# Two-block trunk with gated FFNs, SSD mixer and short convolution

A Trainium2 kernel in Tile, and a series of changes to it. Each change is traced through the code, then its result is given.

The kernel keeps the residual stream `x` transposed in SBUF and streams all projection weights through `Weights`, which loads units by DMA and splits each into an `F32R` high part on ScalarE and a low part on VectorE. TensorE accumulates the products of high and low parts in PSUM tiles from `single` and `pair`; VectorE and ScalarE read them out, apply norms and activations, and add residuals. In `ssd`, `dt_path` computes a softplus, `decay_path` turns `ac` into cumulative decays, and the steps in `SSD_STEPS` process two chunks of 128 tokens, with a state passed from the first to the second. The framework derives semaphores from the accesses to each tile, and `behind` adds ordering edges without semaphores. The final norm multiplies the stream, transposed back to token rows, by a per-token factor before the output DMA.

## The inputs

The reference program's inputs, by name, type and shape:

~~~text
x: float32 [1, 256, 1024]
norm_w: float32 [2, 3, 1024]
ffn_w_gate: float32 [2, 2, 1024, 2816]
ffn_w_up: float32 [2, 2, 1024, 2816]
ffn_w_down: float32 [2, 2, 2816, 1024]
ssd_w_in: float32 [1, 1024, 5152]
ssd_conv_w: float32 [1, 4, 3072]
ssd_conv_b: float32 [1, 3072]
ssd_dt_bias: float32 [1, 32]
ssd_a_log: float32 [1, 32]
ssd_d: float32 [1, 32]
ssd_norm_w: float32 [1, 2048]
ssd_w_out: float32 [1, 2048, 1024]
sc_w_in: float32 [1, 1024, 3072]
sc_conv_w: float32 [1, 3, 1024]
sc_w_out: float32 [1, 1024, 1024]
final_norm_w: float32 [1024]
~~~

## The kernel

This version passes the check below.

~~~python
from contextlib import ExitStack
import numpy as np
import concourse.bacc as bacc
import concourse.bass as bass
import concourse.tile as tile
from concourse import mybir
from concourse._compat import with_exitstack
from concourse.bass_utils import run_bass_kernel_spmd
F32 = mybir.dt.float32
F32R = mybir.dt.float32r
AF = mybir.ActivationFunctionType
ALU = mybir.AluOpType
P = 128
T = 256
D = 1024
DFF = 2816
KD = D // P
KF = DFF // P
NH = 32
DI = 2048
EPS = 1e-5
UNIT = 8 * P
C_NORM = 0
C_FINAL = C_NORM + 48
C_SSDN = C_FINAL + 8
C_CW = C_SSDN + 16
C_CB = C_CW + 96
C_SCW = C_CB + 24
C_DSK = C_SCW + 24
C_DTB = C_DSK + 16
C_ALOG = C_DTB + 32
C_ALL = C_ALOG + 32
def tile_order():
    o = []
    def col(a, c, ks, w=P):
        o.extend((a, k * P, c, w) for k in ks)
    def heads(cols, nk, last):
        for a, c in cols:
            col(a, c, range(nk - last))
        for a, c in cols:
            col(a, c, range(nk - last, nk))
    def ffn(i, j, first=False):
        g, u, d = f"gate{i}{j}", f"up{i}{j}", f"down{i}{j}"
        if first:
            for k in range(KD):
                col(g, 0, [k])
                col(u, 0, [k])
        else:
            heads([(g, 0), (u, 0)], KD, 2)
        for m in range(1, KF):
            col(g, m * P, range(KD))
            col(u, m * P, range(KD))
        heads([(d, 0), (d, P)], KF, 2)
        for m in range(2, KD):
            col(d, m * P, range(KF))
    ffn(0, 0, True)
    s = "ssd_in"
    b0, c0 = DI + DI, DI + DI + 512
    heads([(s, b0), (s, c0)], KD, 1)
    col(s, DI + 3072, range(KD), NH)
    for g in range(1, 4):
        col(s, b0 + g * P, range(KD))
        col(s, c0 + g * P, range(KD))
    for step in SSD_STEPS:
        kind, h = step[0], int(step[1])
        if kind in "xz":
            col(s, (DI if kind == "x" else 0) + (2 * h + int(step[2])) * P, range(KD))
        if kind == "o":
            for k, m in out_order(h, int(step[2])):
                col("ssd_out", m * P, [k])
    ffn(0, 1)
    ffn(1, 0)
    s = "sc_in"
    heads([(s, 0), (s, D), (s, 2 * D)], KD, 2)
    for m in range(1, KD):
        for b in range(3):
            col(s, b * D + m * P, range(KD))
    heads([("sc_out", 0), ("sc_out", P)], KD, 2)
    for m in range(2, KD):
        col("sc_out", m * P, range(KD))
    ffn(1, 1)
    return o
SSD_STEPS = (
    "d0 d1 x00 x01 z00 x10 x11 c0 z01 d2 x20 x21 t0 c1 x30 x31 z10 d3 x40 x41 t1 z11 x50 x51 c2 "
    "x60 x61 c3 x70 x71 "
    "e0 z20 u0 e1 z21 u1 y0 t2 z30 e2 z31 u2 y1 t3 z40 e3 z41 u3 n0 y2 t4 z50 r0 e4 z51 u4 y3 t5 "
    "o00 e5 o01 u5 n1 o02 y4 t6 z60 r1 e6 z61 u6 y5 o03 t7 z70 e7 z71 u7 n2 o10 y6 o11 r2 y7 o12 o13 "
    "n3 o20 o21 r3 o22 o23 o30 o31 o32 o33"
).split()
SILU_TILES = 4
RELU_HEADS = 2
def out_order(g, q):
    ks = range(4 * g, 4 * g + 4)
    if g < 3:
        return [(ks[q], m) for m in range(KD)]
    return [(k, m) for k in ks for m in (2 * q, 2 * q + 1)]
def units():
    us, cur, w, cap = [], [], 0, 2 * P
    for t in tile_order():
        if w + t[3] > cap:
            us.append(cur)
            cur, w = [], 0
            cap = 2 * P if len(us) < KD else UNIT
        cur.append(t)
        w += t[3]
    us.append(cur)
    return us
class Weights:
    LOOK = 2
    RAW = 5
    def __init__(self, nc, pool, flat, us):
        self.nc, self.pool, self.flat, self.us = nc, pool, flat, us
        self.raw, self.parts = {}, {}
        self.loaded = self.split_to = self.cur = self.idx = 0
        self.off = 0
    def load(self):
        u = self.loaded
        w = sum(t[3] for t in self.us[u])
        r = self.pool.tile([P, UNIT], F32, tag="raw", name=f"raw{u}", bufs=self.RAW)
        src = self.flat[self.off : self.off + P * w].rearrange("(p c) -> p c", p=P)
        self.nc.sync.dma_start(r[:, :w], src)
        self.off += P * w
        self.raw[u] = (r, w)
        self.loaded += 1
    def split(self):
        u = self.split_to
        while self.loaded <= min(u + self.RAW - 1, len(self.us) - 1):
            self.load()
        r, w = self.raw.pop(u)
        hi = self.pool.tile([P, UNIT], F32R, tag="whi", name=f"whi{u}", bufs=self.LOOK + 2)
        lo = self.pool.tile([P, UNIT], F32R, tag="wlo", name=f"wlo{u}", bufs=self.LOOK + 2)
        self.nc.scalar.copy(hi[:, :w], r[:, :w])
        self.nc.vector.tensor_sub(lo[:, :w], r[:, :w], hi[:, :w].bitcast(F32))
        self.parts[u] = (hi, lo)
        self.split_to += 1
    def next(self, a, r0, c0):
        if self.idx == len(self.us[self.cur]):
            self.parts.pop(self.cur)
            self.cur += 1
            self.idx = 0
        while self.split_to <= min(self.cur + self.LOOK, len(self.us) - 1):
            self.split()
        u = self.us[self.cur]
        t = u[self.idx]
        assert t[:3] == (a, r0, c0), (t, a, r0, c0)
        o = sum(x[3] for x in u[: self.idx])
        self.idx += 1
        hi, lo = self.parts[self.cur]
        return hi[:, o : o + t[3]], lo[:, o : o + t[3]]
@with_exitstack
def trunk(ctx: ExitStack, tc: tile.TileContext, xT, flat, par, cst, out):
    nc = tc.nc
    vec, act, pe = nc.vector, nc.scalar, nc.tensor
    const = ctx.enter_context(tc.tile_pool(name="const", bufs=1))
    wp = ctx.enter_context(tc.tile_pool(name="wp", bufs=2))
    big = ctx.enter_context(tc.tile_pool(name="big", bufs=1))
    tmp = ctx.enter_context(tc.tile_pool(name="tmp", bufs=2))
    psum = ctx.enter_context(tc.tile_pool(name="psum", bufs=1, space=bass.MemoryType.PSUM))
    dram = ctx.enter_context(tc.tile_pool(name="dram", bufs=1, space=bass.MemoryType.DRAM))
    W = Weights(nc, wp, flat, units())
    xa = const.tile([P, KD + KD * T], F32, tag="x", name="x")
    x = xa[:, KD:].rearrange("p (k t) -> p k t", k=KD)
    pr = const.tile([P, C_ALL], F32, tag="pr", name="pr")
    cs = const.tile([P, 3, P], F32, tag="cs", name="cs")
    meanD = const.tile([P, P], F32, tag="meanD", name="meanD")
    vec.memset(meanD, 1.0 / D)
    epst = const.tile([P, 1], F32, tag="eps", name="eps")
    vec.memset(epst, EPS)
    cuts = [0] + [KD + k * T for k in (1, 2, 4, 6, 8)]
    for a, b in zip(cuts, cuts[1:]):
        W.load()
        nc.sync.dma_start(xa[:, a:b], xT[:, a:b])
    nc.sync.dma_start(pr, par)
    nc.sync.dma_start(cs, cst)
    ident, tri, tris = cs[:, 0], cs[:, 1], cs[:, 2]
    ones = const.tile([P, 2], F32, tag="ones", name="ones")
    vec.memset(ones, 1.0)
    mhalf = const.tile([P, 2], F32, tag="mhalf", name="mhalf")
    vec.memset(mhalf, -0.5)
    def c(i):
        return pr[:, i : i + 1]
    n = [0]
    def nm(s):
        n[0] += 1
        return f"{s}_{n[0]}"
    def pair():
        return psum.tile([P, 2, 512], F32, tag="pp", name=nm("pp"), bufs=2)
    def single():
        return psum.tile([P, 512], F32, tag="ps", name=nm("ps"), bufs=4)
    def sb(tag, shape, bufs=2, dt=F32):
        return tmp.tile(shape, dt, tag=tag, name=nm(tag), bufs=bufs)
    def behind(i, first):
        if first is not None:
            tc.add_manual_dep(
                i.ins, first.ins.name,
                mybir.DependencyInfo(mybir.DependencyClass.NoSync, mybir.DependencyReason.DATA),
                reason="order",
            )
        return i
    def mm(ps, a, k, col, xs, first, last):
        hi, lo = W.next(a, k * P, col)
        if last:
            pe.matmul(ps[:, :T], lo, xs[:, 0], start=False, stop=False)
        pe.matmul(ps, hi, xs.rearrange("p a t -> p (a t)"), start=first, stop=last)
        if not last:
            pe.matmul(ps[:, :T], lo, xs[:, 0], start=False, stop=False)
    def mm3(ps, a, k, col, xs, first, last):
        hi, lo = W.next(a, k * P, col)
        pe.matmul(ps, hi, xs[:, 0], start=first, stop=False)
        pe.matmul(ps, hi, xs[:, 1], start=False, stop=False)
        trail.append(pe.matmul(ps, lo, xs[:, 0], start=False, stop=last))
    trail = []
    def run(f, tgts, nk, xs, last=0):
        cuts = ((0, nk - last), (nk - last, nk))
        if last == nk:
            cuts = [(k, k + 1) for k in range(nk)]
        for lo_k, hi_k in cuts:
            for ps, a, col in tgts:
                for k in range(lo_k, hi_k):
                    f(ps, a, k, col, xs[k], k == 0, k == nk - 1)
    def hilo(dst, src):
        act.copy(dst[:, 0], src)
        vec.tensor_sub(dst[:, 1], src, dst[:, 0].bitcast(F32))
    st = {}
    xt = []
    xw = big.tile([P, KD, T], F32, tag="xw", name="xw", bufs=1)
    def feed(m, widx, sq=True):
        xm = x[:, m]
        if widx is None:
            act.activation(xw[:, m], xm, AF.Copy, scale=c(C_FINAL + m))
        else:
            w = c(C_NORM + widx * 8 + m) if widx else xa[:, m : m + 1]
            t = big.tile([P, 2, T], F32R, tag="xhl", name=nm("xhl"), bufs=KD)
            act.activation(t[:, 0], xm, AF.Copy, scale=w)
            vec.scalar_tensor_tensor(
                t[:, 1], xm, w, t[:, 0].bitcast(F32), op0=ALU.mult, op1=ALU.subtract
            )
            st.setdefault("xhl", []).append(t)
        if sq:
            squares(m, last=widx is None and m == KD - 1)
    def squares(m, first=None, last=False):
        xm = x[:, m]
        if last:
            st["last"] = sb("sq", [P, T], 2)
            vec.tensor_mul(st["last"], xm, xm)
        elif m == 0:
            s = st["sq"] = sb("sqs", [P, T], 2)
            behind(act.activation(s, xm, AF.Square), first)
        else:
            q = sb("sq", [P, T], 2)
            behind(act.activation(q, xm, AF.Square), first)
            vec.tensor_add(st["sq"], st["sq"], q)
    def rms_inv(mean, sq):
        ps = single()
        pe.matmul(ps[:, :T], mean, sq, start=True, stop=True)
        r = sb("rt", [P, T], 1)
        act.activation(r, ps[:, :T], AF.Sqrt, bias=epst)
        v = sb("inv", [P, T], 2)
        vec.reciprocal(v, r)
        return v
    def tok_inv(scale, sq):
        ps = single()
        for b in range(2):
            pe.matmul(
                ps[:, 2 * b : 2 * b + 2], sq[:, b * P : (b + 1) * P], ones, start=True, stop=True
            )
        v = sb("tv", [P, 2], 2)
        act.activation(v, ps[:, 0:4:2], AF.Identity, bias=epst, scale=scale)
        nc.gpsimd.tensor_tensor(v, v, mhalf, op=ALU.pow)
        return v
    def spread(v):
        q = single()
        for b in range(2):
            pe.matmul(
                q[:, b * P : (b + 1) * P], v[:, b : b + 1].broadcast_to([P, P]), ident,
                start=True, stop=True,
            )
        return q[:, :T]
    def residual(m, ps, scale, widx):
        xm = x[:, m]
        t = sb("u4", [P, T], 2)
        vec.scalar_tensor_tensor(t, ps[:, T:], scale, xm, op0=ALU.mult, op1=ALU.add)
        vec.scalar_tensor_tensor(xm, ps[:, :T], scale, t, op0=ALU.mult, op1=ALU.add)
        feed(m, widx)
    def both(a):
        return a.unsqueeze(1).broadcast_to([P, 2, T])
    def split_act(t, sg, a, v):
        behind(act.copy(t[:, 0], sg), a)
        behind(vec.tensor_sub(t[:, 1], sg, t[:, 0].bitcast(F32)), v)
    def ffn(i, j, nxt):
        xs = st.pop("xhl")
        g, u, d = f"gate{i}{j}", f"up{i}{j}", f"down{i}{j}"
        acts = []
        inv = None
        done = None
        for m in range(KF):
            pp = pair()
            last = 0 if m else 2 if "sq" in st else KD
            run(mm, [(pp[:, 0], g, m * P), (pp[:, 1], u, m * P)], KD, xs, last)
            pb = sb("t2a", [P, 2, T], 2)
            s = sb("t2b", [P, 2, T], 3)
            first = act.copy(pb, pp[:, :, T:]), vec.tensor_add(s, pp[:, :, :T], pb)
            if done:
                split_act(*done, *first)
            if m == 0:
                if "sq" not in st:
                    for k in range(KD):
                        squares(k, first[0])
                inv = rms_inv(meanD, st.pop("sq"))
            vec.tensor_mul(s, s, both(inv))
            sg = sb("u3", [P, T], 2)
            silu = act.activation(sg, s[:, 0], AF.Silu)
            vec.tensor_mul(sg, sg, s[:, 1])
            t = big.tile([P, 2, T], F32R, tag="blk", name=nm("ac"), bufs=KF)
            acts.append(t)
            done = t, sg
        split_act(*done, None, None)
        if nxt is None:
            behind(act.activation(sb("rt", [P, T], 1)[:, :1], epst, AF.Sqrt), silu)
        project(d, KF, acts, 2, 0.5, nxt)
    def turn(m, first=None):
        for b in range(2):
            behind(
                pe.transpose(
                    xt[b][:, m // 4, m % 4 * P : (m % 4 + 1) * P], xw[:, m, b * P : (b + 1) * P], ident
                ),
                first,
            )
    def project(a, nk, ins, last, scale, nxt, head=2):
        if nxt is None:
            xt.extend([pair(), pair()])
        ps = [single() for _ in range(head)]
        run(mm, [(ps[m], a, m * P) for m in range(head)], nk, ins, last)
        for m in range(head):
            residual(m, ps[m], scale, nxt)
        for m in range(head, KD):
            p1 = single()
            run(mm, [(p1, a, m * P)], nk, ins)
            residual(m, p1, scale, nxt)
            if nxt is None:
                for k in [0, 1] if m == 3 else [m - 2] if m > 3 else []:
                    turn(k)
        if nxt is None:
            turn(KD - 2)
    def ssd(nxt):
        xs = st.pop("xhl")
        sq = st.pop("sq")
        ea = sb("ea", [P, NH], 1)
        tc.keep_in_program_order(act.activation(ea, pr[:, C_ALOG : C_ALOG + NH], AF.Exp))
        def conv_silu(dst, u, ct):
            a = sb("u2", [P, T], 3)
            def w(k):
                return c(C_CW + ct * 4 + k)
            act.activation(a, u, AF.Identity, bias=c(C_CB + ct), scale=w(3))
            for sh in (1, 2, 3):
                vec.scalar_tensor_tensor(
                    a[:, sh:], u[:, : T - sh], w(3 - sh), a[:, sh:], op0=ALU.mult, op1=ALU.add
                )
            silu(dst, a)
        exps, silus = [], []
        def silu(dst, src):
            silus.append(behind(act.activation(dst, src, AF.Silu), exps[0] if exps else None))
        b0, c0 = 2 * DI, 2 * DI + 512
        bT = [sb(f"bT{g}", [P, T], 1) for g in range(4)]
        cT = [sb(f"cT{g}", [P, T], 1) for g in range(4)]
        cbm = [sb(f"cbm{g}", [P, 2, P], 1) for g in range(4)]
        bk = [sb(f"bk{g}", [P, P], 1) for g in range(4)]
        raw = [None] * 4
        def bc(g):
            pp = pair()
            run(
                mm3,
                [(pp[:, 0, :T], "ssd_in", b0 + g * P), (pp[:, 1, :T], "ssd_in", c0 + g * P)],
                KD, xs, 1 if g == 0 else 0,
            )
            return pp
        def bc_norm(g, pp):
            raw[g] = sb("bc", [P, 2, T], 3)
            vec.tensor_mul(raw[g], pp[:, :, :T], both(inv))
        def bc_conv(g):
            conv_silu(bT[g], raw[g][:, 0], 16 + g)
            conv_silu(cT[g], raw[g][:, 1], 20 + g)
        def renorm(m):
            f = sb("u1", [P, T], 3)
            vec.tensor_mul(f, x[:, m], inv)
            w = c(C_NORM + 8 + m)
            t = big.tile([P, 2, T], F32R, tag="blk", name=nm("xn"), bufs=KF)
            act.activation(t[:, 0], f, AF.Copy, scale=w)
            vec.scalar_tensor_tensor(
                t[:, 1], f, w, t[:, 0].bitcast(F32), op0=ALU.mult, op1=ALU.subtract
            )
            return t
        def dt_path():
            pt = single()
            for b in range(2):
                pe.transpose(pt[:, b * NH : (b + 1) * NH], db[:NH, b * P : (b + 1) * P], ident[:NH, :NH])
            v, e, s, z, q, dt = (sb(f"dt{k}", [P, 2, NH], 1) for k in range(6))
            vec.tensor_add(
                v,
                pt[:, : 2 * NH].rearrange("p (b h) -> p b h", b=2),
                pr[:, C_DTB : C_DTB + NH].unsqueeze(1).broadcast_to([P, 2, NH]),
            )
            vec.scalar_tensor_tensor(e, v, -1.0, v, op0=ALU.mult, op1=ALU.max)
            act.activation(e, e, AF.Exp, scale=-1.0)
            vec.tensor_scalar_add(s, e, 2.0)
            vec.reciprocal(s, s)
            vec.tensor_mul(s, e, s)
            vec.tensor_mul(z, s, s)
            vec.tensor_scalar_mul(q, z, 1.0 / 15)
            for k in (13, 11, 9, 7, 5, 3):
                vec.scalar_tensor_tensor(q, q, 1.0 / k, z, op0=ALU.add, op1=ALU.mult)
            vec.scalar_tensor_tensor(q, q, 1.0, s, op0=ALU.add, op1=ALU.mult)
            vec.tensor_scalar_max(v, v, 0.0)
            vec.scalar_tensor_tensor(dt, q, 2.0, v, op0=ALU.mult, op1=ALU.add)
            ac = sb("ac", [P, 2, NH], 1)
            vec.scalar_tensor_tensor(
                ac, dt, -1.0, ea.unsqueeze(1).broadcast_to([P, 2, NH]), op0=ALU.mult, op1=ALU.mult
            )
            return dt, ac
        def decay_path(dt, ac, first):
            pa = single()
            behind(
                pe.matmul(
                    pa[:, : 2 * NH], tri, ac.rearrange("p b h -> p (b h)"), start=True, stop=True
                ),
                first,
            )
            pe.matmul(pa[:, 2 * NH : 3 * NH], tris, ac[:, 0], start=True, stop=True)
            pc = single()
            for b in range(2):
                pe.matmul(pc[:NH, b * P : (b + 1) * P], ac[:, b], tri, start=True, stop=True)
            at = sb("at", [P, T], 1)
            act.copy(at[:NH], pc[:NH, :T])
            ad = dram.tile([NH, T], F32, tag="ad", name="ad")
            nc.scalar.dma_start(ad, at[:NH])
            acs = sb("acs", [P, 2, NH], 1)
            vec.tensor_copy(acs, pa[:, : 2 * NH].rearrange("p (b h) -> p b h", b=2))
            dd = sb("dd", [P, NH], 1)
            exps.append(act.activation(dd, pa[:, 2 * NH : 3 * NH], AF.Exp))
            vec.tensor_mul(dd, dd, dt[:, 0])
            return acs, dd, ad
        def cb_path(g):
            pcb = single()
            for ch in range(2):
                sl = slice(ch * P, (ch + 1) * P)
                pe.matmul(pcb[:, sl], bT[g][:, sl], cT[g][:, sl], start=True, stop=True)
            pe.transpose(pcb[:, T : T + P], bT[g][:, :P], ident)
            vec.tensor_mul(
                cbm[g],
                pcb[:, :T].rearrange("p (b t) -> p b t", b=2),
                tri.unsqueeze(1).broadcast_to([P, 2, P]),
            )
            act.copy(bk[g], pcb[:, T : T + P])
        pp = bc(0)
        inv = sb("inv", [P, T], 2)
        act.copy(inv, spread(tok_inv(1.0 / D, sq)))
        pdt = single()
        run(mm, [(pdt[:NH], "ssd_in", DI + 3072)], KD, xs)
        db = sb("db", [P, T], 1)
        act.copy(db[:NH], pdt[:NH, T:])
        vec.tensor_add(db[:NH], pdt[:NH, :T], db[:NH])
        vec.tensor_mul(db[:NH], db[:NH], inv[:NH])
        bc_norm(0, pp)
        pp = bc(1)
        xn = [renorm(m) for m in range(4)]
        bc_norm(1, pp)
        with tc.high_priority(offset=400):
            dt, ac = dt_path()
        pp = bc(2)
        xn += [renorm(m) for m in range(4, 8)]
        bc_norm(2, pp)
        pp = bc(3)
        with tc.high_priority(offset=400):
            acs, dd, ad = decay_path(dt, ac, trail[-1])
        bc_norm(3, pp)
        xh, zh, gp = {}, {}, {}
        xdt, xdec, mt, ce, acb, state = {}, {}, {}, {}, {}, {}
        outs = [None] * 16
        def bcast(h):
            a = acb[h] = sb("acb", [P, 4, T], 2)
            nc.scalar.dma_start(a, ad[4 * h : 4 * h + 4].partition_broadcast(P))
        def do_x(h, e):
            if e == 0:
                xh[h] = big.tile([P, 2, T], F32, tag="blk", name=nm("xs"), bufs=KF)
            ps = single()
            run(mm3, [(ps[:, :T], "ssd_in", DI + (2 * h + e) * P)], KD, xn)
            conv_silu(xh[h][:, e], ps[:, :T], 2 * h + e)
        def do_z(h, e):
            if e == 0:
                zh[h] = big.tile([P, 2, T], F32, tag="blk", name=nm("zs"), bufs=KF)
            ps = single()
            run(mm3, [(ps[:, :T], "ssd_in", (2 * h + e) * P)], KD, xn)
            z = zh[h][:, e]
            if 2 * h + e < SILU_TILES:
                silu(z, ps[:, :T])
            else:
                th = sb("u3", [P, T], 2)
                act.activation(th, ps[:, :T], AF.Tanh, scale=0.5)
                vec.scalar_tensor_tensor(z, th, 1.0, ps[:, :T], op0=ALU.add, op1=ALU.mult)
        def do_t(h):
            pt = single()
            for ch in range(2):
                for e in range(2):
                    pe.transpose(
                        pt[:, ch * T + e * P : ch * T + (e + 1) * P],
                        xh[h][:, e, ch * P : (ch + 1) * P],
                        ident,
                    )
            ptv = pt.rearrange("p (c h q) -> p c h q", c=2, h=4)
            hs = slice(4 * h, 4 * h + 4)
            a = xdt[h] = sb("t2a", [P, 2, 4, 64], 2)
            vec.tensor_mul(a, ptv, dt[:, :, hs].unsqueeze(3).broadcast_to([P, 2, 4, 64]))
            b = xdec[h] = sb("xdec", [P, 4, 64], 2)
            vec.tensor_mul(b, ptv[:, 0], dd[:, hs].unsqueeze(2).broadcast_to([P, 4, 64]))
        def do_e(h):
            g = h // 2
            a = acb[h]
            e = mt[h] = sb("mt", [P, 4, T], 2)
            for q in range(4):
                for ch in range(2):
                    sl = slice(ch * P, (ch + 1) * P)
                    hd = 4 * h + q
                    if q < RELU_HEADS:
                        act.activation(
                            e[:, q, sl], a[:, q, sl], AF.Relu, bias=acs[:, ch, hd : hd + 1], scale=-1.0
                        )
                    else:
                        vec.tensor_scalar(
                            e[:, q, sl], a[:, q, sl], acs[:, ch, hd : hd + 1], 0.0,
                            op0=ALU.subtract, op1=ALU.min,
                        )
            behind(act.activation(e[:, :RELU_HEADS], e[:, :RELU_HEADS], AF.Exp, scale=-1.0), silus[-1])
            behind(act.activation(e[:, RELU_HEADS:], e[:, RELU_HEADS:], AF.Exp), silus[-1])
            vec.tensor_mul(
                e, e, cbm[g].rearrange("p b t -> p (b t)").unsqueeze(1).broadcast_to([P, 4, T])
            )
            f = ce[h] = sb("t2b", [P, 4, P], 3)
            behind(act.activation(f, a[:, :, P:], AF.Exp), silus[-1])
            vec.tensor_mul(f, f, cT[g][:, P:].unsqueeze(1).broadcast_to([P, 4, P]))
            if h + 2 < 8:
                bcast(h + 2)
        def do_u(h):
            ps = single()
            pe.matmul(
                ps[:, :T], bk[h // 2], xdec[h].rearrange("p h q -> p (h q)"), start=True, stop=True
            )
            s = state[h] = sb("state", [P, T], 2)
            act.copy(s, ps[:, :T])
        def do_y(h):
            g = h // 2
            s = state[h]
            py = single()
            for ch in range(2):
                for e in range(2):
                    for b in range(2):
                        hd = 2 * e + b
                        o = py[64 * b : 64 * b + 64, e * T + ch * P : e * T + (ch + 1) * P]
                        pe.matmul(
                            o, xdt[h][:, ch, hd], mt[h][:, hd, ch * P : (ch + 1) * P],
                            start=True, stop=ch == 0,
                        )
                        if ch == 1:
                            pe.matmul(
                                o, s[:, hd * 64 : (hd + 1) * 64], ce[h][:, hd], start=False, stop=True
                            )
            for e in range(2):
                m = 2 * h + e
                y = sb("u4", [P, T], 2)
                vec.scalar_tensor_tensor(
                    y, xh[h][:, e], c(C_DSK + m), py[:, e * T : (e + 1) * T], op0=ALU.mult, op1=ALU.add
                )
                z = zh[h][:, e]
                if m < SILU_TILES:
                    vec.tensor_mul(z, y, z)
                else:
                    vec.scalar_tensor_tensor(z, y, 0.5, z, op0=ALU.mult, op1=ALU.mult)
                if m % 4 == 0:
                    gp[g] = sb("gsq", [P, T], 2)
                    act.activation(gp[g], z, AF.Square)
                else:
                    q = sb("sq", [P, T], 2)
                    act.activation(q, z, AF.Square)
                    nc.gpsimd.tensor_add(gp[g], gp[g], q)
        def group_norm(g):
            iv = spread(tinv[g])
            for m in range(4 * g, 4 * g + 4):
                z = zh[m // 2][:, m % 2]
                f = sb("u4", [P, T], 2)
                vec.scalar_tensor_tensor(f, z, c(C_SSDN + m), iv, op0=ALU.mult, op1=ALU.mult)
                if g < 2:
                    t = big.tile([P, 2, T], F32R, tag="xhl", name=nm("gn"), bufs=KD)
                else:
                    t = big.tile([P, 2, T], F32R, tag="blk", name=nm("gn"), bufs=KF)
                outs[m] = t
                hilo(t, f)
        tinv = {}
        def do_n(g):
            tinv[g] = tok_inv(1.0 / 512, gp[g])
        acc = []
        def do_o(g, q):
            if not acc:
                acc.extend([pair(), pair()])
            for k, m in out_order(g, q):
                hi, lo = W.next("ssd_out", k * P, m * P)
                o = acc[m // 4][:, m % 4 // 2, m % 2 * T : (m % 2 + 1) * T]
                xk = outs[k]
                pe.matmul(o, hi, xk[:, 0], start=k == 0 and m % 2 == 0, stop=False)
                pe.matmul(o, hi, xk[:, 1], start=False, stop=False)
                pe.matmul(o, lo, xk[:, 0], start=False, stop=k == 15 and m % 2 == 1)
                if k == 15 and m % 2 == 1:
                    for mm_ in (m - 1, m):
                        xm = x[:, mm_]
                        o = acc[m // 4][:, m % 4 // 2, mm_ % 2 * T : (mm_ % 2 + 1) * T]
                        vec.tensor_add(xm, o, xm)
                        feed(mm_, nxt)
        bcast(0)
        bcast(1)
        todo = {
            "x": do_x, "z": do_z, "t": do_t, "e": do_e, "u": do_u, "y": do_y, "n": do_n, "r": group_norm,
            "c": cb_path, "d": bc_conv, "o": do_o,
        }
        for step in SSD_STEPS:
            todo[step[0]](*map(int, step[1:]))
    def shortconv(nxt):
        xs = st.pop("xhl")
        sq = st.pop("sq")
        outs = []
        inv = inv2 = None
        for m in range(KD):
            ps = [single() for _ in range(3)]
            run(mm3, [(ps[b][:, :T], "sc_in", b * D + m * P) for b in range(3)], KD, xs, 2 if m == 0 else 0)
            if m == 0:
                inv = rms_inv(meanD, sq)
                inv2 = sb("inv2", [P, T], 1)
                vec.tensor_mul(inv2, inv, inv)
            q = sb("u1", [P, T], 3)
            act.copy(q, ps[1][:, :T])
            vec.tensor_mul(q, ps[2][:, :T], q)
            vec.tensor_mul(q, q, inv2)
            v = sb("u2", [P, T], 3)
            def w(k):
                return c(C_SCW + m * 3 + k)
            act.activation(v, q, AF.Copy, scale=w(2))
            for sh in (1, 2):
                vec.scalar_tensor_tensor(
                    v[:, sh:], q[:, : T - sh], w(2 - sh), v[:, sh:], op0=ALU.mult, op1=ALU.add
                )
            vec.tensor_mul(v, ps[0][:, :T], v)
            vec.tensor_mul(v, v, inv)
            t = big.tile([P, 2, T], F32R, tag="blk", name=nm("sv"), bufs=KF)
            hilo(t, v)
            outs.append(t)
        project("sc_out", KD, outs, 2, 1.0, nxt)
    act.activation(sb("tv", [P, 2], 2)[:, :1], epst, AF.Silu)
    ps = single()
    for _ in range(8):
        pe.matmul(ps[:, :P], meanD, meanD, start=True, stop=True)
    for m in range(KD):
        if m < 4:
            W.split()
        feed(m, 0, sq=False)
    ffn(0, 0, 1)
    ssd(2)
    ffn(0, 1, 3)
    ffn(1, 0, 4)
    shortconv(5)
    ffn(1, 1, None)
    parts = st.pop("sq"), st.pop("last")
    inv = sb("tv", [P, 2], 2)
    ps = [single(), single()]
    for i, sq in enumerate(parts):
        for b in range(2):
            summed = pe.matmul(
                ps[b][:, :2], sq[:, b * P : (b + 1) * P], ones, start=i == 0, stop=i == 1
            )
    turn(KD - 1, summed)
    for b in range(2):
        act.activation(inv[:, b : b + 1], ps[b][:, :1], AF.Sqrt, bias=epst, scale=1.0 / D)
        vec.reciprocal(inv[:, b : b + 1], inv[:, b : b + 1])
    for c0, c1 in ((0, 512), (512, D)):
        for b in range(2):
            src = xt[b][:, c0 // 512, c0 % 512 : c0 % 512 + c1 - c0]
            dst = big.tile([P, 512], F32, tag="blk", name=nm("out"), bufs=KF)[:, : c1 - c0]
            if b == 0:
                act.activation(dst, src, AF.Copy, scale=inv[:, b : b + 1])
            else:
                vec.tensor_scalar_mul(dst, src, inv[:, b : b + 1])
            nc.sync.dma_start(out[b * P : (b + 1) * P, c0:c1], dst)
def per_channel(a):
    a = np.asarray(a, np.float32)
    t = a.shape[-1] // P
    return a.reshape(-1, t, P).transpose(2, 0, 1)
def kernel(**inputs):
    z = {k: np.asarray(v) for k, v in inputs.items()}
    src = {"ssd_in": z["ssd_w_in"][0], "ssd_out": z["ssd_w_out"][0],
           "sc_in": z["sc_w_in"][0], "sc_out": z["sc_w_out"][0]}
    for i in range(2):
        for j in range(2):
            src[f"gate{i}{j}"] = z["ffn_w_gate"][i, j]
            src[f"up{i}{j}"] = z["ffn_w_up"][i, j]
            src[f"down{i}{j}"] = z["ffn_w_down"][i, j]
    us = units()
    flat = np.empty(sum(P * t[3] for u in us for t in u), np.float32)
    o = 0
    for u in us:
        w = sum(t[3] for t in u)
        blk = flat[o : o + P * w].reshape(P, w)
        cc = 0
        for a, r0, c0, wd in u:
            blk[:, cc : cc + wd] = src[a][r0 : r0 + P, c0 : c0 + wd]
            cc += wd
        o += P * w
    xT = z["x"][0].reshape(T, KD, P).transpose(2, 1, 0).reshape(P, KD * T)
    xT = np.concatenate([per_channel(z["norm_w"][0, 0]).reshape(P, KD), xT], axis=1)
    par = np.concatenate(
        [
            per_channel(z["norm_w"]).reshape(P, 48),
            per_channel(z["final_norm_w"]).reshape(P, 8),
            per_channel(z["ssd_norm_w"]).reshape(P, 16),
            per_channel(z["ssd_conv_w"]).transpose(0, 2, 1).reshape(P, 96),
            per_channel(z["ssd_conv_b"]).reshape(P, 24),
            per_channel(z["sc_conv_w"]).transpose(0, 2, 1).reshape(P, 24),
            per_channel(np.repeat(z["ssd_d"][0], 64)).reshape(P, 16),
            np.broadcast_to(z["ssd_dt_bias"], (P, NH)),
            np.broadcast_to(z["ssd_a_log"], (P, NH)),
        ],
        axis=1,
    )
    par = np.ascontiguousarray(par)
    i = np.arange(P)
    cst = np.stack(
        [i[:, None] == i[None], i[:, None] <= i[None], i[:, None] > i[None]], axis=1
    ).astype(np.float32)
    arrays = {"xT": xT, "flat": flat, "par": par, "cst": cst}
    nc = bacc.Bacc("TRN2", target_bir_lowering=False, num_devices=1)
    args = [
        nc.dram_tensor(k, a.shape, mybir.dt.from_np(a.dtype), kind="ExternalInput").ap()
        for k, a in arrays.items()
    ]
    out = nc.dram_tensor("out", (T, D), F32, kind="ExternalOutput").ap()
    with tile.TileContext(nc) as tc:
        trunk(tc, *args, out)
    r = run_bass_kernel_spmd(nc, [arrays], core_ids=[0])
    return np.asarray(r.results[0]["out"]).reshape(1, T, D)
~~~

## The check

Each version is built for the chip and then run in the instruction-level simulator with its race detector on. The run must end, and the outputs must be finite and agree with the reference within bounds. A version can fail by a data race (a PSUM bank conflict among them), a semaphore race, a deadlock, NaN or inf, wrong values, a read of memory that it has not written, or a refusal by the build. The simulator fills memory that was never written with NaN and refuses most reads of bytes that still belong to an earlier tile. Tile gives a tile its slot at its first write; tiles of one tag take their slots in the order in which the code first writes them, while other ready work may be reordered; a deadlock over slots is found when the kernel is built.

## Change 1, to the kernel above

~~~diff
--- before.py
+++ after.py
@@ -347,6 +347,7 @@
         sq = st.pop("sq")
         ea = sb("ea", [P, NH], 1)
         tc.keep_in_program_order(act.activation(ea, pr[:, C_ALOG : C_ALOG + NH], AF.Exp))
+        nc.gpsimd.tensor_scalar_mul(ea, ea, -1.0)
         def conv_silu(dst, u, ct):
             a = sb("u2", [P, T], 3)
             def w(k):
@@ -402,20 +403,21 @@
             )
             vec.scalar_tensor_tensor(e, v, -1.0, v, op0=ALU.mult, op1=ALU.max)
             act.activation(e, e, AF.Exp, scale=-1.0)
-            vec.tensor_scalar_add(s, e, 2.0)
+            vec.tensor_scalar(s, e, 0.5, 1.0, op0=ALU.mult, op1=ALU.add)
             vec.reciprocal(s, s)
-            vec.tensor_mul(s, e, s)
-            vec.tensor_mul(z, s, s)
-            vec.tensor_scalar_mul(q, z, 1.0 / 15)
-            for k in (13, 11, 9, 7, 5, 3):
-                vec.scalar_tensor_tensor(q, q, 1.0 / k, z, op0=ALU.add, op1=ALU.mult)
-            vec.scalar_tensor_tensor(q, q, 1.0, s, op0=ALU.add, op1=ALU.mult)
-            vec.tensor_scalar_max(v, v, 0.0)
-            vec.scalar_tensor_tensor(dt, q, 2.0, v, op0=ALU.mult, op1=ALU.add)
+            pool = nc.gpsimd
+            pool.tensor_mul(s, e, s)
+            pool.tensor_mul(z, s, s)
+            co = [1.0 / (k * 2.0 ** (k - 1)) for k in range(1, 17, 2)]
+            pool.tensor_scalar(q, z, co[7], co[6], op0=ALU.mult, op1=ALU.add)
+            for a in co[5::-1]:
+                pool.tensor_mul(q, q, z)
+                pool.tensor_scalar_add(q, q, a)
+            pool.tensor_mul(q, q, s)
+            pool.tensor_scalar_max(v, v, 0.0)
+            pool.tensor_add(dt, q, v)
             ac = sb("ac", [P, 2, NH], 1)
-            vec.scalar_tensor_tensor(
-                ac, dt, -1.0, ea.unsqueeze(1).broadcast_to([P, 2, NH]), op0=ALU.mult, op1=ALU.mult
-            )
+            pool.tensor_mul(ac, dt, ea.unsqueeze(1).broadcast_to([P, 2, NH]))
             return dt, ac
         def decay_path(dt, ac, first):
             pa = single()
~~~

The change negates `ea` in place on GpSimd, moves most of the `dt_path` arithmetic from VectorE to GpSimd, and evaluates the logarithm series with rescaled coefficients `co`. Two things are to be checked: whether the polynomial in `co`, with `s` formed from `0.5 * e + 1`, equals log(1 + `e`), and whether `ac` equals minus `dt` times the exponential of the `C_ALOG` columns.

`vec.tensor_scalar(s, e, 0.5, 1.0, op0=ALU.mult, op1=ALU.add)` and the reciprocal give 2/(e+2), so `pool.tensor_mul(s, e, s)` leaves s = 2w with w = e/(e+2), and z is 4w². `co` holds eight values 1/(k·2^(k-1)) for k = 1, 3, ..., 15. The Horner form starts from `co[7]` and `co[6]`, and `co[5::-1]` supplies the other six, down to `co[0]`. After the multiplication by `s` each term is s^k/(k·2^(k-1)) = 2w^k/k, which is the series of log(1+e). As e is at most 1, w is at most 1/3 and the first omitted term is below 1e-9.

ScalarE writes `ea`; GpSimd negates it and later reads it for `ac`. The access tracking puts a semaphore between the two engines. On GpSimd each core serves its own 16 partitions, by the Trainium skill's "GPSIMD Engine Reference", and both instructions stay within a partition. `dt` carries no sign, `ea` carries one, so `ac` is minus `dt` times the exponential.

Verdict: it passes the check.

Result: the version passed the check.

## Change 2, on top of change 1

~~~diff
--- before.py
+++ after.py
@@ -403,17 +403,17 @@
             )
             vec.scalar_tensor_tensor(e, v, -1.0, v, op0=ALU.mult, op1=ALU.max)
             act.activation(e, e, AF.Exp, scale=-1.0)
-            vec.tensor_scalar(s, e, 0.5, 1.0, op0=ALU.mult, op1=ALU.add)
+            vec.tensor_scalar_add(s, e, 2.0)
             vec.reciprocal(s, s)
             pool = nc.gpsimd
             pool.tensor_mul(s, e, s)
             pool.tensor_mul(z, s, s)
-            co = [1.0 / (k * 2.0 ** (k - 1)) for k in range(1, 17, 2)]
-            pool.tensor_scalar(q, z, co[7], co[6], op0=ALU.mult, op1=ALU.add)
-            for a in co[5::-1]:
+            pool.tensor_scalar(q, z, 1.0 / 15, 1.0 / 13, op0=ALU.mult, op1=ALU.add)
+            for k in (11, 9, 7, 5, 3, 1):
                 pool.tensor_mul(q, q, z)
-                pool.tensor_scalar_add(q, q, a)
+                pool.tensor_scalar_add(q, q, 1.0 / k)
             pool.tensor_mul(q, q, s)
+            pool.tensor_scalar_mul(q, q, 2.0)
             pool.tensor_scalar_max(v, v, 0.0)
             pool.tensor_add(dt, q, v)
             ac = sb("ac", [P, 2, NH], 1)
~~~

The change forms `s` in `dt_path` from `e + 2` again, replaces the `co` coefficients by reciprocals of odd integers, and doubles `q` after its multiplication by `s`. Two things are to be checked: whether the Horner loop, starting from `1.0 / 15` and `1.0 / 13`, applies each coefficient to its own power of `z`, and whether the factor 2 enters `dt` exactly once, before `v` is added.

`vec.tensor_scalar_add(s, e, 2.0)`, the reciprocal and `pool.tensor_mul(s, e, s)` give s = w = e/(e+2), and z is w². The first GpSimd line that the change adds sets q = z/15 + 1/13. Each of the six passes, k = 11, 9, 7, 5, 3, 1, multiplies by `z` and then adds 1/k. The 1/15 is therefore multiplied by `z` seven times, 1/13 six times, 1/11 five times, and the final 1 not at all. The product with `s` is w + w³/3 + ... + w^15/15, the series of atanh(w) up to its eighth term.

`pool.tensor_scalar_mul(q, q, 2.0)` stands after `pool.tensor_mul(q, q, s)` and before `pool.tensor_add(dt, q, v)`. Neither `s` nor the coefficients contain another 2, so q becomes 2·atanh(w) = log(1+e). `v` is clamped at 0 by its own instruction and is not doubled. With e = exp(-|v|), the sum is log(1+exp(v)), a positive `dt`, and the product with the negated `ea` keeps `ac` negative.

Verdict: it passes the check.

Result: the version passed the check.

## Change 3, on top of change 1

~~~diff
--- before.py
+++ after.py
@@ -347,7 +347,6 @@
         sq = st.pop("sq")
         ea = sb("ea", [P, NH], 1)
         tc.keep_in_program_order(act.activation(ea, pr[:, C_ALOG : C_ALOG + NH], AF.Exp))
-        nc.gpsimd.tensor_scalar_mul(ea, ea, -1.0)
         def conv_silu(dst, u, ct):
             a = sb("u2", [P, T], 3)
             def w(k):
~~~

The change removes the GpSimd instruction that multiplies `ea` by -1.0 and leaves the arithmetic of `dt_path` as it stands. Two things are to be checked: whether the GpSimd read of `ea` in `dt_path` is ordered after the ScalarE `Exp` that writes it, and whether `ac` equals minus `dt` times the exponential of the `C_ALOG` columns when it reaches `decay_path`.

`pool.tensor_mul(ac, dt, ea.unsqueeze(1).broadcast_to([P, 2, NH]))` is the only reader of `ea` that remains, and the `Exp` activation on ScalarE is the only writer. Both touch the same tile, so the access tracking orders the GpSimd instruction after the ScalarE write. The value read is the finished exponential, and this place holds.

That exponential is positive, and the product with `dt` contains no -1.0. `dt` is the sum of log(1+e) and `v` clamped at 0, hence positive as well. `ac` reaches `decay_path` as plus `dt` times the exponential.

There `pe.matmul(pa[:, 2 * NH : 3 * NH], tris, ac[:, 0], start=True, stop=True)` adds, for row p, the 127 - p later tokens of the first chunk, and `AF.Exp` of that sum goes to `dd`. With negative terms the result is at most 1. With positive terms row 0 adds 127 of them; at a `dt` of 0.693 and an exponential of 2 the sum is 176. The fp32 exponential ends at 88.7, so `dd` holds infinities.

Verdict: it produces NaN or inf.

Result: the version produced NaN or inf.

~~~text
NonfiniteError: dt.float32@ps_218_2386_set+64:[[512, 128], [1, 32]]_acted has 1461 nonfinite elements, 35.6689453125%
~~~

## Change 4, on top of change 2

~~~diff
--- before.py
+++ after.py
@@ -347,7 +347,6 @@
         sq = st.pop("sq")
         ea = sb("ea", [P, NH], 1)
         tc.keep_in_program_order(act.activation(ea, pr[:, C_ALOG : C_ALOG + NH], AF.Exp))
-        nc.gpsimd.tensor_scalar_mul(ea, ea, -1.0)
         def conv_silu(dst, u, ct):
             a = sb("u2", [P, T], 3)
             def w(k):
@@ -381,9 +380,9 @@
         def bc_conv(g):
             conv_silu(bT[g], raw[g][:, 0], 16 + g)
             conv_silu(cT[g], raw[g][:, 1], 20 + g)
-        def renorm(m):
+        def renorm(m, first=None):
             f = sb("u1", [P, T], 3)
-            vec.tensor_mul(f, x[:, m], inv)
+            behind(vec.tensor_mul(f, x[:, m], inv), first)
             w = c(C_NORM + 8 + m)
             t = big.tile([P, 2, T], F32R, tag="blk", name=nm("xn"), bufs=KF)
             act.activation(t[:, 0], f, AF.Copy, scale=w)
~~~

The change removes the GpSimd multiplication of `ea` by -1.0 and routes the first multiplication in `renorm` through `behind` with a new optional argument `first`. Two things are to be checked: whether `ac` reaches `decay_path` as minus `dt` times the exponential of the `C_ALOG` columns, and whether `behind` accepts the value of `first` that each `renorm` call supplies without altering the order.

In the version it starts from, the minus sign of `ac` lies in `nc.gpsimd.tensor_scalar_mul(ea, ea, -1.0)` alone; the line `pool.tensor_mul(ac, dt, ea.unsqueeze(1).broadcast_to([P, 2, NH]))` has none. With the first line gone, `ea` stays a positive exponential. `dt` is 2·atanh(e/(e+2)) plus `v` clamped at 0, also positive, so `ac` is positive.

`decay_path` multiplies `ac[:, 0]` by `tris`, so row p of `pa[:, 2 * NH : 3 * NH]` is a sum of 127 - p positive numbers, and `exps.append(act.activation(dd, pa[:, 2 * NH : 3 * NH], AF.Exp))` exponentiates it. At a `dt` of 0.693, a head with exponential 2 adds 1.386 per token, and 65 tokens give 90.1. That exceeds 88.7, the limit of a finite fp32 exponential, so rows 0 to 62 of that head are infinite in `dd`.

Both calls, `renorm(m) for m in range(4)` and the one over `range(4, 8)`, leave `first` at `None`. `behind` then skips `add_manual_dep` and returns the instruction, so the second place holds and the sign alone decides.

Verdict: it produces NaN or inf.

Result: the version produced NaN or inf.

~~~text
NonfiniteError: dt.float32@ps_218_2387_set+64:[[512, 128], [1, 32]]_acted has 1461 nonfinite elements, 35.6689453125%
~~~
